# A change to a kernel

A Trainium2 kernel in Tile. Each change is traced through the code before it is run; then its result is given, and at the end why.

## The inputs

From the reference program:

~~~python
D_MODEL = 1024
BATCH = 1
SEQ = 512
DEPTH = 2
GRID_W = 64
CTX_LEN = 256
N_EVEN = (DEPTH + 1) // 2
N_ODD = DEPTH // 2
H_A = 4
DK_A = 128
DV_A = 128
H_B = 4
DK_B = 64
DV_B = 128
CONV_W = 3
CHUNK = 32
MIX_W = H_A * DV_A + H_B * DV_B
N_HEADS_C = 8
N_KV_C = 2
GROUP_C = N_HEADS_C // N_KV_C
HEAD_DIM = 128
AXIS_DIM = HEAD_DIM // 2
Q_BLOCK = 128
ROPE_THETA = 10000.0
D_QKV_C = (N_HEADS_C + 2 * N_KV_C) * HEAD_DIM
D_FF = ((8 * D_MODEL // 3 + 255) // 256) * 256
AB_SPLIT = (H_A * DK_A, H_A * DV_A, H_A * DV_A, H_A * DK_A, H_A * DK_A,
            2 * H_B * DK_B, H_B * DV_B, H_B * DV_B, 4 * H_B)
D_AB_IN = sum(AB_SPLIT)
kernel_name = "hybrid_hgrn2_mlstm_gqa_prefix_dit"
_drawn_inputs = setup_inputs
def setup_inputs(seed: int = 0) -> dict:
    key = jax.random.key(seed)
    ks = jax.random.split(key, 20)
    f32 = jnp.float32
    def nrm(k, shape, s):
        return jax.random.normal(k, shape, f32) * s
    ig_b = nrm(ks[11], (N_EVEN, 2, H_B), 0.01)
    fg_b = jnp.linspace(3.0, 6.0, H_B, dtype=f32) + nrm(ks[12], (N_EVEN, 2, H_B), 0.01)
    return {
        "x": nrm(ks[0], (BATCH, SEQ, D_MODEL), 1.0),
        "c": nrm(ks[1], (BATCH, D_MODEL), 1.0),
        "ctx": nrm(ks[2], (BATCH, CTX_LEN, D_MODEL), 1.0),
        "c_ctx": nrm(ks[3], (D_MODEL,), 1.0),
        "ada_w": nrm(ks[4], (DEPTH, D_MODEL, 6 * D_MODEL), 0.5 * D_MODEL ** -0.5),
        "ada_b": nrm(ks[5], (DEPTH, 6 * D_MODEL), 0.02),
        "norm_g": 1.0 + nrm(ks[6], (DEPTH, 4, D_MODEL), 0.02),
        "ffn_w_in": nrm(ks[7], (DEPTH, D_MODEL, 2 * D_FF), D_MODEL ** -0.5),
        "ffn_w_out": nrm(ks[8], (DEPTH, D_FF, D_MODEL), D_FF ** -0.5),
        "ab_w_in": nrm(ks[9], (N_EVEN, D_MODEL, D_AB_IN), D_MODEL ** -0.5),
        "ab_conv": nrm(ks[10], (N_EVEN, CONV_W, 2 * H_B * DK_B), CONV_W ** -0.5),
        "ab_gate_b": jnp.stack([ig_b, fg_b], axis=2).reshape(N_EVEN, 4, H_B),
        "hgrn_lb": nrm(ks[13], (2, DEPTH + 1, H_A * DK_A), 0.1),
        "ab_out_g": 1.0 + nrm(ks[14], (N_EVEN, MIX_W), 0.02),
        "ab_w_out": nrm(ks[15], (N_EVEN, MIX_W, D_MODEL), MIX_W ** -0.5),
        "attn_w_qkv": nrm(ks[16], (N_ODD, D_MODEL, D_QKV_C), D_MODEL ** -0.5),
        "attn_qk_g": 1.0 + nrm(ks[17], (N_ODD, 2, HEAD_DIM), 0.02),
        "attn_w_out": nrm(ks[18], (N_ODD, N_HEADS_C * HEAD_DIM, D_MODEL), (N_HEADS_C * HEAD_DIM) ** -0.5),
    }
def setup_inputs(seed=0):
    import zlib
    import numpy as np
    out = dict(_drawn_inputs(seed))
    spreads = {}
    factors = {'norm_g': 2.846, 'hgrn_lb': 5.124, 'ab_out_g': 8.0, 'attn_qk_g': 8.0}
    for name, (base, spread) in spreads.items():
        noise = np.random.default_rng([zlib.crc32(name.encode()), seed]).standard_normal(out[name].shape)
        drawn = base * np.exp(spread * noise) if base else spread * noise
        out[name] = __import__('jax').numpy.asarray(drawn.astype(out[name].dtype))
    for name, factor in factors.items():
        out[name] = (out[name] * factor).astype(out[name].dtype)
    return out
~~~

## The kernel

This version passes the check below. Parts that the changes do not touch are left out, as marked.

~~~python
from contextlib import ExitStack
import numpy as np
import concourse.bass as bass
import concourse.tile as tile
from concourse import mybir
from concourse._compat import with_exitstack
F32 = mybir.dt.float32
F32R = mybir.dt.float32r
BF16 = mybir.dt.bfloat16
I32 = mybir.dt.int32
AF = mybir.ActivationFunctionType
ALU = mybir.AluOpType
AX = mybir.AxisListType
PSUM = bass.MemoryType.PSUM
DRAM = bass.MemoryType.DRAM
P = 128
D = 1024
KD = D // P
CTX = 256
LAT = 512
T = CTX + LAT
NT = T // P
DFF = 2816
NF = DFF // P
EPS = 1e-6
WB = 6
RB = 3
EB = 3
NPJ = 10
NT3 = 9
GRID_W = 64
STEPS = (1, 1, 2, 3, 4)
L1D = 2
QB = 3
PRB = 3
TD = 2
MD = 4
ALL = slice(256, 1024)
C_ID, C_MF, C_MR, C_DF, C_DR, C_RST = 0, 128, 256, 384, 512, 640
C_W = 640 + T
C_NF, C_NR, C_I2 = C_W, C_W + 128, C_W + 256
C_ALL = C_I2 + 64
def shape_constants():
    s = np.arange(P)[:, None]
    t = np.arange(P)[None, :]
    same = (s // 32) == (t // 32)
    c = np.zeros((P, C_ALL), np.float32)
    c[:, C_ID:C_ID + P] = s == t
    c[:, C_MF:C_MF + P] = s <= t
    c[:, C_MR:C_MR + P] = s >= t
    c[:, C_DF:C_DF + P] = same & (s <= t)
    c[:, C_DR:C_DR + P] = same & (s >= t)
    c[:, C_NF:C_NF + P] = np.where(s <= t, 0.0, -1e30)
    c[:, C_NR:C_NR + P] = np.where(s >= t, 0.0, -1e30)
    c[:, C_I2:C_I2 + 64] = (s % 64) == np.arange(64)[None, :]
    c[:, C_RST:C_RST + T] = (np.arange(T) % 32 != 0)[None, :]
    pos = np.arange(LAT)
    inv = np.power(np.float32(10000.0), -np.arange(0, 64, 2, dtype=np.float32) / np.float32(64)).astype(np.float32)
    ang = np.stack([(pos // GRID_W).astype(np.float32)[:, None] * inv,
                    (pos % GRID_W).astype(np.float32)[:, None] * inv], axis=1)
    cos, sin = np.cos(ang), np.sin(ang)
    cosf = np.concatenate([cos, cos], axis=-1).reshape(LAT, P)
    sinf = np.concatenate([-sin, sin], axis=-1).reshape(LAT, P)
    rope = np.stack([cosf, sinf], axis=0).astype(np.float32)
    return c, rope
SB = 1
SA = (0, 0)
SC = 3
SD = 2
L1E = 3
PI = 3
FB = "3sTSTsTSTT" + "aasAASbsbBSBccCC" * 3 + "aaAAbbBBccCC"
A0 = (2, 2, 2)
A1 = (3, 3, 2)
A2 = (2, 1, 2)
VL, QF, OT = 3, 2, (0, 7, 9, 11)
YC = 704
HALVES = ((slice(0, 512),) * 2, (slice(512, 1024),) * 2)
class Net:
    def __init__(self, ctx, tc, ins, out, dbg=None):
        self.ctx, self.tc, self.nc = ctx, tc, tc.nc
        self.i, self.out = ins, out
        self.dbg_out = dbg or {}
        self.n = 0
    def nm(self, s):
        self.n += 1
        return f"{s}_{self.n}"
    def dbg(self, name, ap, sl=None):
        if name in self.dbg_out:
            dst = self.dbg_out[name]
            self.nc.sync.dma_start(dst if sl is None else dst[sl], ap)
    def pool(self, ctx, name, bufs=1, space=None):
        kw = {"reuse_waits": "tile"} if space is None else {"space": space}
        return ctx.enter_context(self.tc.tile_pool(name=name, bufs=bufs, **kw))
    def psa(self):
        return self.ps_a.tile([P, 1024], F32, tag="psa", name=self.nm("psa"))
    def psb(self):
        return self.ps_b.tile([P, 512], F32, tag="psb", name=self.nm("psb"))
    def psc(self):
        return self.ps_c.tile([P, 512], F32, tag="psc", name=self.nm("psc"))
    def wload(self, src, m, n):
        raw = self.wpool.tile([P, m, n], F32, tag="raw", name=self.nm("raw"), bufs=RB)
        self.nc.sync.dma_start(raw, src)
        return raw
    def wsplit(self, dst_pool, tag, src, m, n, scale=None, bufs=None, raw=None):
        nc = self.nc
        if raw is None:
            raw = self.wload(src, m, n)
        hi = dst_pool.tile([P, m, n], F32R, tag=tag, name=self.nm("wh"), bufs=bufs)
        lo = dst_pool.tile([P, m, n], F32R, tag=tag, name=self.nm("wl"), bufs=bufs)
        if scale is None:
            nc.scalar.copy(hi, raw)
            nc.vector.tensor_tensor(lo, raw, hi.bitcast(F32), ALU.subtract)
        else:
            nc.scalar.activation(hi, raw, AF.Copy, scale=scale)
            nc.vector.scalar_tensor_tensor(
                lo.rearrange("p m n -> p (m n)"), raw.rearrange("p m n -> p (m n)"), scale,
                hi.bitcast(F32).rearrange("p m n -> p (m n)"), ALU.mult, ALU.subtract)
        return hi, lo
    def w_main(self, src, m, n, scale=None):
        return self.wsplit(self.wpool, "w", src, m, n, scale, bufs=WB)
    def w_ext(self, src, m, n, scale=None):
        return self.wsplit(self.xpool, "wx", src, m, n, scale, bufs=self.xbufs)
    def w_more(self, src, m, n, scale=None):
        return self.wsplit(self.ypool, "wy", src, m, n, scale, bufs=2)
    def cols(self, w2d, c0, n=P):
        return w2d[:, c0:c0 + n].rearrange("(k p) n -> p k n", p=P)
    SEG = ((256, 0, 256), (512, 256, 512))
    def proj_t(self, ps, wh, wl, hh, hl, segs=SEG, nk=KD):
        mm = self.nc.tensor.matmul
        if len(segs) > 1 and max(n for _, _, n in segs) == 256:
            for sg in segs:
                self.proj_t(ps, wh, wl, hh, hl, (sg,), nk)
            return
        for k in range(nk):
            for st, movs in ((wh, (hh, hl)), (wl, (hh,))):
                for mi, mv in enumerate(movs):
                    first = k == 0 and st is wh and mi == 0
                    last = k == nk - 1 and st is wl
                    for o, t0, n in segs:
                        mm(ps[:, o:o + n], st[:, k, :], mv[:, k, t0:t0 + n], start=first, stop=last)
    def natural_w(self, w2d, c0, ext=None):
        return [(ext[q] if ext else self.w_main)(w2d[q * 512:(q + 1) * 512, c0:c0 + 256].rearrange("(k p) n -> p k n", p=P), 4, 256)
                for q in range(2)]
    def proj_n(self, ws, hT, pair):
        mm = self.nc.tensor.matmul
        ps = self.psa()
        hh, hl = hT
        for t in range(2):
            o = ps[:, t * 512:t * 512 + 256]
            t0 = (2 * pair + t) * P
            for k in range(KD):
                wh, wl = ws[k // 4]
                for j, (a, b) in enumerate(((hh, wh), (hh, wl), (hl, wh))):
                    mm(o, a[:, k, t0:t0 + P], b[:, k % 4, :], start=k == 0 and j == 0, stop=k == KD - 1 and j == 2)
        return ps.rearrange("p (t n) -> p t n", t=2)[:, :, 0:256]
    def rstd(self, ms, n):
        nc = self.nc
        e = self.small.tile([P, n], F32, tag=f"e{n}", name=self.nm("e"), bufs=3)
        r = self.small.tile([P, n], F32, tag=f"r{n}", name=self.nm("r"), bufs=4)
        nc.vector.tensor_scalar(e, ms, EPS, None, ALU.add)
        self.powered = nc.gpsimd.tensor_tensor(r, e, self.mhalf[:, :n], ALU.pow).ins
        return r
    def row_rstd(self, x_ap, junk):
        ms = self.small.tile([P, 1], F32, tag="ms", name=self.nm("ms"), bufs=4)
        self.squared = self.nc.scalar.activation(junk, x_ap, AF.Square, scale=1.0 / 32.0, accum_out=ms).ins
        return self.rstd(ms, 1)
    def setup(self):
        nc, ctx, i = self.nc, self.ctx, self.i
        self.const = self.pool(ctx, "const")
        self.small = self.pool(ctx, "small", 2)
        self.wpool = self.pool(ctx, "wpool")
        self.hpool = self.pool(ctx, "hpool")
        self.dram = self.pool(ctx, "dram", 1, DRAM)
# ... lines 175 to 177 left out
        self.ident = self.const.tile([P, P], F32, name="ident")
        self.ident_r = self.const.tile([P, P], F32R, name="ident_r")
        self.mhalf = self.const.tile([P, 8], F32, name="mhalf")
        nc.gpsimd.memset(self.mhalf, -0.5)
        warm = self.small.tile([P, 8], F32, tag="warm", name="warm", bufs=1)
        nc.scalar.activation(warm, self.mhalf, AF.Sigmoid)
        self.par = self.const.tile([P, 124], F32, name="par")
        self.ab = self.const.tile([P, 2, 4, 2, KD], F32, name="ab")
        self.sil = self.const.tile([P, KD, 32], F32, name="sil")
        self.lb = self.const.tile([P, 8], F32, name="lb")
        self.oml = self.const.tile([P, 8], F32, name="oml")
        nc.vector.memset(self.sil, 0.0)
        self.pick = self.const.tile([P, 2, 32], F32, name="pick")
# ... lines 191 to 193 left out
    def constants(self):
        nc, work = self.nc, self.work
        self.cst = work.tile([P, C_W - P], F32, tag="cst", name="cst", bufs=1)
        self.neg_r = [work.tile([P, P], F32R, tag=f"neg{d}", name=f"neg{d}", bufs=1) for d in range(2)]
        self.i2_r = work.tile([P, 64], F32R, tag="i2", name="i2_r", bufs=1)
        self.selp = work.tile([P, 4, P], F32R, tag="selp", name="selp", bufs=1)
        nc.sync.dma_start(self.cst, self.i["cst"][:, P:C_W])
        st = self.wpool.tile([P, 1024], F32, tag="raw", name="cst2", bufs=RB)
# ... lines 202 to 219 left out
    def params(self):
        nc = self.nc
        ps = self.psb()
        nc.tensor.transpose(ps[:, :16], self.prow[:16, 0:P], self.ident[:16, :16])
        nc.vector.tensor_copy(self.par[:, :16], ps[:, :16])
        sg = self.small.tile([P, 16], F32, tag="sg16", name="sg16")
        nc.scalar.activation(sg, self.par[:, 0:16], AF.Sigmoid)
        nc.vector.tensor_tensor(self.sil[:, :, 0:2].rearrange("p k v -> p v k"),
                                self.par[:, 0:16].rearrange("p (v k) -> p v k", k=KD),
                                sg.rearrange("p (v k) -> p v k", k=KD), ALU.mult)
    def lower_bounds(self):
        nc = self.nc
        lbv = self.par[:, 80:104].rearrange("p (d j h) -> p d j h", j=3, h=4)
        mx = self.small.tile([P, 2, 4], F32, tag="lbm", name="lbm")
        nc.vector.tensor_tensor(mx, lbv[:, :, 0], lbv[:, :, 1], ALU.max)
        nc.vector.tensor_tensor(mx, mx, lbv[:, :, 2], ALU.max)
        ex = self.small.tile([P, 3, 2, 4], F32, tag="lbe", name="lbe")
        for j in range(3):
            nc.vector.tensor_tensor(ex[:, j], lbv[:, :, j], mx, ALU.subtract)
        nc.scalar.activation(ex, ex, AF.Exp)
        sm = self.small.tile([P, 2, 4], F32, tag="lbs", name="lbs")
# ... lines 241 to 245 left out
    def ada_bias(self, l, kind):
        bias = self.small.tile([P, 256], F32, tag="adab", name=self.nm("adab"), bufs=1)
        self.nc.gpsimd.memset(bias, 0.0)
        for v in range(2):
            self.nc.gpsimd.dma_start(bias.rearrange("(j r) c -> j r c", r=32)[:, v, :],
                                     self.i["ada_b"][l, kind * D:(kind + 1) * D].rearrange("(j c) -> j c", c=256))
        return bias
    def ada(self, l, kind, pool=None):
# ... lines 254 to 257 left out
        acc = None if pool is None else [pool.tile([P, D], F32, tag="res", name=self.nm("acc"), bufs=4) for _ in vs]
        for k in range(KD):
            w = self.wpool.tile([P, 1024], F32, tag="raw", name=self.nm("adaw"), bufs=RB)
# ... lines 261 to 278 left out
        a = self.small.tile([P, 256], F32, tag="adas", name=self.nm("adas"), bufs=1)
        nc.vector.tensor_tensor(a, ps[:, 0:256], bias, ALU.add)
        if kind in (2, 5):
            ni = 1 if kind == 2 else 3
            gn = self.small.tile([P, 256], F32, tag="adab", name=self.nm("adag"), bufs=1)
# ... lines 284 to 288 left out
            dr = self.dram.tile([2, 1024], F32, name=self.nm(f"gate{l}{kind}"))
# ... lines 290 to 294 left out
        yield
        pt = self.psb()
        for q in range(2):
            nc.tensor.transpose(pt[:, q * P:(q + 1) * P], a[:, q * P:(q + 1) * P], self.ident)
        tv = pt[:, 0:256].rearrange("p (q j r) -> p j q r", j=4, r=32)
        slot, ni = {0: (1, 0), 1: (0, 0), 3: (3, 2), 4: (2, 2)}[kind]
        for v in range(2):
# ... lines 302 to 308 left out
    def gate_tile(self, pool, l, which, v):
        g = pool.tile([P, D], F32, tag="G", name=self.nm("G"), bufs=1)
        self.nc.gpsimd.dma_start(g, self.gates[(l, which)][v:v + 1, :].broadcast_to([P, D]))
        return g
    def new_h(self):
        h = self.hpool.tile([P, KD, T], F32R, tag="h", name=self.nm("hh"), bufs=2)
        l = self.hpool.tile([P, KD, T], F32R, tag="h", name=self.nm("hl"), bufs=2)
        return h, l
    def modulate_pair(self, l, kind, pair, xn, hT, c0=None):
# ... lines 318 to 321 left out
        for k2 in range(KD // 2):
# ... lines 323 to 328 left out
            m = self.small.tile([P, 2, 256], F32, tag="et", name=self.nm("mod"), bufs=EB)
# ... lines 330 to 334 left out
            nc.vector.tensor_copy(ho, m)
            nc.vector.tensor_tensor(hl[:, 2 * k2:2 * k2 + 2, c0:c0 + 256], m, ho.bitcast(F32), ALU.subtract)
    def x_rows(self, i):
        if i < 2:
            return self.i["ctx"][0, i * P:(i + 1) * P, :]
        return self.i["x"][0, (i - 2) * P:(i - 1) * P, :]
    def begin(self, opool, pool, res):
# ... lines 342 to 345 left out
        raw = opool.tile([P, NT, D], F32, tag="oall", name="xraw", bufs=1)
        self.prow = self.wpool.tile([P, 1024], F32, tag="raw", name="prow", bufs=RB)
# ... lines 348 to 353 left out
        for i in range(NT):
            nc.sync.dma_start(raw[:, i, :], self.x_rows(i))
        rooms = [lambda: self.t3("ada0", (P, 3, 256))] * 9 + [lambda: self.v4("ada0", (P, 3, 256))] * 4
        rooms += [lambda d=d: self.work.tile([P, 3, 256], F32, tag=f"at{d}", name=self.nm("ada0"), bufs=1) for d in range(2)]
        rooms += rooms[:9]
        aw, early = [], []
        def ada_load():
            j, shift = divmod(len(aw), 2)
            aw.append([])
            for k0, n in ((0, 3), (3, 3), (6, 2)):
                t = rooms.pop(0)()
                c0 = (1 - shift) * D + j * 256
                nc.sync.dma_start(t[:, 0:n, :], ada_w[k0 * P:(k0 + n) * P, c0:c0 + 256]
                                  .rearrange("(k p) n -> p k n", p=P))
                aw[-1] += [t[:, q, :] for q in range(n)]
        ada_load()
        early.append(self.wload(self.cols(w2, 1536), KD, P))
        ada_load()
        early.append(self.wload(self.cols(w2, 2048), KD, P))
        ada_load()
        ada_load()
        for i in range(NT):
            junk = self.small.tile([P, D], BF16, tag="et", name=self.nm("junk"), bufs=EB)
            r = self.row_rstd(raw[:, i, :], junk)
            cv = nc.vector.tensor_scalar(raw[:, i, :], raw[:, i, :], r, None, ALU.mult)
            if i == PI:
                with ExitStack() as cx:
                    self.behind(cx, [cv.ins, self.squared])
                    self.params()
        b0 = self.small.tile([P, 2 * KD], F32, tag="b0", name="b0", bufs=1)
        pick = self.small.tile([P, 2], F32, tag="pick4", name="pick4", bufs=1)
        with ExitStack() as cx:
            self.behind(cx, [cv.ins])
            ps = self.psb()
            nc.tensor.transpose(ps[:, :80], self.prow[:80, P:2 * P], self.ident[:80, :80])
            nc.vector.tensor_copy(self.par[:, 16:80], ps[:, :64])
            nc.vector.tensor_copy(b0[:, 0:KD], ps[:, 64:64 + KD])
            nc.vector.tensor_scalar(b0[:, KD:], ps[:, 64 + KD:80], 1.0, None, ALU.add)
            nc.vector.tensor_reduce(pick, self.ident.rearrange("p (g r) -> p r g", r=32)[:, 0:2, :], AX.X, ALU.add)
        early.append(self.wload(self.cols(w2, 0), KD, P))
        ada_load()
        xt = [pool.tile([P, T], F32, tag="pj", name=self.nm("xt"), bufs=self.npj) for _ in range(KD)]
        z = {}
        n = dict.fromkeys("TsSaAbBcC", 0)
        def turn(dst, k, i):
            return nc.tensor.transpose(dst, raw[:, i, k * P:(k + 1) * P], self.ident).ins
        def wsplit(d, insts):
            with ExitStack() as cy:
                self.behind(cy, insts)
                early[d] = self.wsplit(self.wpool, "w", None, KD, P, bufs=WB, raw=early[d])
        def modulate(k):
            t = xt[k]
            for v, sl in ((1, slice(0, CTX)), (0, slice(CTX, T))):
                nc.vector.tensor_scalar(t[:, sl], t[:, sl], self.ab[:, 0, 0, v, k:k + 1], self.ab[:, 0, 1, v, k:k + 1],
                                        ALU.mult, ALU.add)
            ca = nc.scalar.copy(hh[:, k, :], t)
            cv = nc.vector.tensor_tensor(hl[:, k, :], t, hh[:, k, :].bitcast(F32), ALU.subtract)
            self.begun = [ca.ins, cv.ins]
        last = None
        for what in FB:
            with ExitStack() as cx:
                self.behind(cx, [last] if last else [])
                if what == "3":
                    pa = [self.psa()[:, ALL] for _ in range(2)]
                    pt = [self.psb()[:, :384] for _ in range(2)]
                    for i in range(NT):
                        for j in range(2):
                            turn(pa[j][:, i * P:(i + 1) * P], j, i)
                        last = turn(pt[i // 3][:, i % 3 * P:i % 3 * P + P], 2, i)
                    wsplit(0, [])
                    nc.vector.tensor_copy(xt[0], pa[0])
                    nc.scalar.copy(xt[1], pa[1])
                    nc.scalar.copy(xt[2][:, 0:384], pt[0])
                    nc.scalar.copy(xt[2][:, 384:T], pt[1])
                elif what == "T":
                    k = 3 + n["T"]
                    pt = [self.psb()[:, :384] for _ in range(2)]
                    for i in range(NT):
                        last = turn(pt[i // 3][:, i % 3 * P:i % 3 * P + P], k, i)
                    nc.scalar.copy(xt[k][:, 0:384], pt[0])
                    nc.vector.tensor_copy(xt[k][:, 384:T], pt[1])
                elif what == "s":
                    w = aw[n["s"]]
                    pc = self.psc()
                    for k in range(KD):
                        g = k % 4
                        last = mm(pc[32 * g:32 * g + 32, 0:256], self.sil[:, k, :], w[k], start=k < 4, stop=k >= 4).ins
                    a = self.small.tile([P, 256], F32, tag="adas", name=self.nm("adas"), bufs=1)
                    nc.vector.tensor_copy(a, pc[:, 0:256])
                    if len(aw) < KD:
                        ada_load()
                elif what == "S":
                    j, shift = divmod(n["S"], 2)
                    o = [pc[:, 256 + 2 * q:258 + 2 * q] for q in range(2)]
                    for q in range(2):
                        last = mm(o[q], a[:, q * P:(q + 1) * P], pick, start=True, stop=True).ins
                    for q in range(2):
                        k = 2 * j + q
                        if shift:
                            nc.vector.tensor_scalar(self.ab[:, 0, 1, :, k], o[q], b0[:, k:k + 1], None, ALU.add)
                        else:
                            nc.vector.scalar_tensor_tensor(
                                self.ab[:, 0, 0, :, k], o[q], b0[:, KD + k:KD + k + 1],
                                self.par[:, 16 + k:17 + k].broadcast_to([P, 2]), ALU.add, ALU.mult)
                    if shift:
                        for q in range(2):
                            modulate(2 * j + q)
                        if j == 0:
                            wsplit(1, self.begun)
                            wsplit(2, [])
                else:
                    lo = what in "ABC"
                    d = "abc".index(what.lower())
                    k = n[what]
                    if d not in z:
                        z[d] = [self.psb()[:, 0:w] for _, _, w in self.SEG] if d == 2 else self.psa()
                    wh, wl = early[d]
                    for j, (st, mv) in enumerate(((wh, hl),) if lo else ((wh, hh), (wl, hh))):
                        for q, (o, t0, w) in enumerate(self.SEG):
                            dst = z[d][q] if d == 2 else z[d][:, o:o + w]
                            last = mm(dst, st[:, k, :], mv[:, k, t0:t0 + w], start=k == 0 and j == 0 and not lo,
                                      stop=k == KD - 1 and lo).ins
                if what in n:
                    n[what] += 1
        with ExitStack() as cx:
            self.behind(cx, self.begun)
            for d in range(2):
                res[d] = self.gates_of(z[d])
            res["q"] = self.pj("q")
            for q, (_, t0, w) in enumerate(self.SEG):
                nc.scalar.copy(res["q"][:, t0:t0 + w], z[2][q])
    def behind(self, cx, insts):
        for r in insts:
            cx.enter_context(self.tc.issue_after(r))
    def proj_chunk(self, c0):
        wh, wl = self.w_main(self.cols(self.i["ab_w_in"][0], c0), KD, P)
        ps = self.psa()
        self.proj_t(ps, wh, wl, *self.hT)
        return ps
    def pj(self, n, shape=(P, T), dt=F32):
        return self.work.tile(list(shape), dt, tag="pj", name=self.nm(n), bufs=self.npj)
    def t3(self, n, shape=(P, T), dt=F32):
        return self.work.tile(list(shape), dt, tag="t3", name=self.nm(n), bufs=self.nt3)
    def v4(self, n, shape):
        return self.work.tile(list(shape), F32, tag="v4", name=self.nm(n), bufs=4)
    def gates_of(self, z):
        sp, sn = self.pj("sp"), self.pj("sn")
        self.nc.scalar.activation(sp, z[:, ALL], AF.Sigmoid)
        self.nc.scalar.activation(sn, z[:, ALL], AF.Sigmoid, scale=-1.0)
        return sp, sn
    def hgrn_proj(self, h, res):
        nc = self.nc
        for d in range(2):
            z = self.proj_chunk(1536 + d * 512 + h * P)
            res[d] = self.gates_of(z)
            yield
        qp = self.proj_chunk(h * P)
        q = self.pj("q")
        nc.scalar.copy(q, qp[:, ALL])
        res["q"] = q
    def project_v(self, c0, g, dst):
        ws = self.natural_w(self.i["ab_w_in"][0], c0 + g * 256)
        for pair in range(3):
            ps = self.proj_n(ws, self.hT, pair)
            for hh in range(2):
                self.nc.scalar.copy(dst(pair, 2 * g + hh), ps[:, :, hh * P:(hh + 1) * P])
    def gate_heads(self, g, ws):
        nc = self.nc
        for pair in range(3):
            ps = self.proj_n(ws, self.hT, pair)
            sg = self.t3("sg", (P, 2, 256))
            nc.scalar.activation(sg, ps, AF.Sigmoid)
            o = self.oall[:, 2 * pair:2 * pair + 2, g * 256:(g + 1) * 256]
            if g < 2:
                nc.vector.tensor_tensor(o, o, ps, ALU.mult)
            nc.vector.tensor_tensor(o, o, sg, ALU.mult)
    def norm_head(self, head):
        nc = self.nc
        o = self.oall[:, :, head * P:(head + 1) * P]
        sq = self.t3("sq", (P, NT, P))
        nc.scalar.activation(sq, o, AF.Square, scale=float(P) ** -0.5)
        ms = self.small.tile([P, NT], F32, tag="ms6", name=self.nm("ms6"), bufs=2)
        nc.vector.tensor_reduce(ms, sq, AX.X, ALU.add)
        r = self.rstd(ms, NT)
        nc.vector.tensor_tensor(o, o, r.unsqueeze(2).broadcast_to([P, NT, P]), ALU.mult)
    def hgrn_scan(self, h, pr):
# ... lines 540 to 544 left out
        for d in range(2):
# ... lines 546 to 558 left out
            nc.vector.tensor_tensor(bm.rearrange("p (c t) -> p c t", t=32), bv,
                                    bv[:, :, mid:mid + 1].broadcast_to([P, 24, 32]), ALU.subtract)
            qe1 = t3("qe1")
            nc.scalar.activation(qe1, bm, AF.Exp)
# ... lines 563 to 568 left out
            dec = self.small.tile([P, 24], F32, tag="dec", name=self.nm("dec"), bufs=2)
# ... lines 570 to 572 left out
            nc.vector.tensor_tensor(ke2.rearrange("p (c t) -> p c t", t=32),
                                    bv[:, :, last:last + 1].broadcast_to([P, 24, 32]), bv, ALU.subtract)
            nc.scalar.activation(ke2, ke2, AF.Exp)
            nc.vector.scalar_tensor_tensor(ke2, sn, oml, ke2, ALU.mult, ALU.mult)
            dv = dec.rearrange("p (i c) -> p i c", c=4)
            pre = self.small.tile([P, NT, 4], F32, tag="pre", name=self.nm("pre"), bufs=2)
            suf = self.small.tile([P, NT, 4], F32, tag="suf", name=self.nm("suf"), bufs=2)
            s64 = self.small.tile([P, NT, 4], F32, tag="s64", name=self.nm("s64"), bufs=2)
            dt = self.small.tile([P, NT], F32, tag="dt", name=self.nm("dt"), bufs=2)
# ... lines 582 to 594 left out
            def c32(ap):
                return ap.rearrange("p (c t) -> p c t", t=32)
            def bc(s):
                return s.rearrange("p i c -> p (i c)").unsqueeze(2).broadcast_to([P, 24, 32])
# ... lines 599 to 612 left out
            for g in range(2):
                pk = self.psb()
                for j in range(3):
                    i = 3 * g + j
                    nc.tensor.transpose(pk[:, j * P:(j + 1) * P], k128[:, i * P:(i + 1) * P], self.ident)
                nc.scalar.copy(kn[:, g * 384:(g + 1) * 384], pk[:, :384])
            order = [0, 1, 2, 3, 4, 5] if d == 0 else [1, 0, 5, 4, 3, 2]
            st = t3("st", (P, NT, P))
# ... lines 621 to 661 left out
        for g in range(2):
            po = self.psb()
            for j in range(3):
# ... lines 665 to 670 left out
                for n, (a, v) in enumerate(seq):
                    nc.tensor.matmul(po[:, j * P:(j + 1) * P], a, v, start=n == 0, stop=n == len(seq) - 1)
            nc.scalar.copy(self.oall[:, 3 * g:3 * g + 3, h * P:(h + 1) * P],
                           po[:, :384].rearrange("p (j t) -> p j t", t=P))
    def mixer0(self, opool, pr):
        nc = self.nc
        self.oall = opool.tile([P, NT, D], F32, tag="oall", name="oall", bufs=1)
        self.at = []
        for d in range(2):
            t = self.work.tile([P, NT, P], F32, tag=f"at{d}", name=f"at{d}", bufs=1)
            with ExitStack() as cx:
                self.behind(cx, self.begun)
                nc.vector.memset(t, 0.0)
            self.at.append(t)
        bg = self.background((0, 2), (0, 3), (0, 4))
        self.va, self.vb = {}, {}
        def v_group(c0, g, store, width):
            for h in (2 * g, 2 * g + 1):
                store[h] = self.v4("v", (P, NT, width))
                if width > P:
                    nc.gpsimd.memset(store[h][:, :, P:width], 1.0)
            self.project_v(c0, g, lambda pair, h: store[h][:, 2 * pair:2 * pair + 2, 0:P])
        with ExitStack() as cx:
            self.behind(cx, self.begun)
            v_group(512, 0, self.va, P)
        for h in range(4):
# ... lines 697 to 729 left out
    def background(self, *chunks, pool=None):
        for l, ch in chunks:
            yield from self.ada(l, ch, pool=pool)
    def steps(self, gen, n):
        for _ in range(n):
            if next(gen, self) is self:
                break
    def mlstm_gates(self):
        nc = self.nc
        raw = self.small.tile([P, KD, 16], F32, tag="graw", name="graw", bufs=1)
        nc.gpsimd.dma_start(raw, self.cols(self.i["ab_w_in"][0], 4096, 16))
        gh = self.wpool.tile([P, KD, P], F32R, tag="w", name="gwh", bufs=WB)
        gl = self.wpool.tile([P, KD, P], F32R, tag="w", name="gwl", bufs=WB)
        nc.gpsimd.memset(gh.bitcast(F32), 0.0)
        nc.gpsimd.memset(gl.bitcast(F32), 0.0)
        gb = self.small.tile([P, 1], F32, tag="gb", name="gb", bufs=1)
        nc.vector.memset(gb, 0.0)
        for g, o in enumerate((0, 64, 32, 96)):
            nc.scalar.copy(gh[:, :, o:o + 4], raw[:, :, g * 4:g * 4 + 4])
            nc.vector.tensor_tensor(gl[:, :, o:o + 4], raw[:, :, g * 4:g * 4 + 4],
                                    gh[:, :, o:o + 4].bitcast(F32), ALU.subtract)
            nc.gpsimd.dma_start(gb[o:o + 4, :], self.i["ab_gate_b"][0, g:g + 1, :].rearrange("o h -> h o"))
        ps = self.psa()
        self.proj_t(ps, gh, gl, *self.hT)
        def row(n, parts=64):
            return self.t3(n, (parts, T))
# ... lines 756 to 762 left out
        nc.scalar.activation(lf, lf, AF.Ln, bias=1.0)
        nc.vector.scalar_tensor_tensor(lf, z, 0.0, lf, ALU.min, ALU.subtract)
        m = row("m")
        f, r = slice(0, 32), slice(32, 64)
# ... lines 767 to 772 left out
        ones = self.small.tile([64, P], F32, tag="mones", name="mones", bufs=1)
# ... lines 774 to 779 left out
        def sm(n):
            return self.small.tile([64, NT], F32, tag=n, name=self.nm(n), bufs=1)
# ... lines 782 to 793 left out
        cf = row("cf", parts=P)
        nc.vector.tensor_tensor(cf[0:64, :], ig, bl, ALU.subtract)
        nc.scalar.activation(cf[64:128, :], m, AF.Exp, scale=-1.0)
        self.gnat = self.small.tile([P, NT, 2, 2, 4], F32, tag="gnat", name="gnat", bufs=1)
        for g in range(2):
            pt = self.psb()
            for j in range(3):
                i = 3 * g + j
                nc.tensor.transpose(pt[:, j * P:(j + 1) * P], cf[:, i * P:(i + 1) * P], self.ident)
            nc.vector.tensor_copy(
                self.gnat[:, 3 * g:3 * g + 3].rearrange("p i w d h -> p (i w d) h"),
                pt[:, :384].rearrange("p (x r) -> p x r", r=32)[:, :, 0:4])
        R = m
        nc.vector.tensor_tensor(R, bl, m, ALU.subtract)
        def stack(n, src, width=T):
            s = self.pj(n, (P, width), F32R)
            nc.scalar.copy(s[0:64, :], src)
            nc.vector.tensor_tensor(s[64:128, :], src, s[0:64, :].bitcast(F32), ALU.subtract)
            return s
        self.rst = stack("rst", R)
# ... lines 814 to 819 left out
        wk = self.t3("wk", (64, 262 + LAT))
        nc.vector.tensor_tensor(wk[:, 0:6], bt, mn, ALU.subtract)
        bm = sm("bm")
        nc.vector.tensor_copy(bm, wk[:, 0:6])
# ... lines 824 to 829 left out
    def mlstm_qk(self, blk):
# ... lines 831 to 833 left out
        for c in (0, 257, 258, 771):
            nc.vector.memset(z[:, c:c + 1], 0.0)
        nc.scalar.copy(z[:, 1:257], ps[:, 256:512])
        nc.scalar.copy(z[:, 259:771], ps[:, 512:1024])
        y = self.t3("y", (P, T + 4))
        def wc(w):
            return self.par[:, 104 + w * 4 + blk:105 + w * 4 + blk]
# ... lines 841 to 850 left out
    def mlstm_pair(self, p):
# ... lines 852 to 854 left out
        for d in range(2):
# ... lines 856 to 858 left out
            dec = self.small.tile([P, NT], F32, tag="mdec", name=self.nm("mdec"), bufs=2)
# ... lines 860 to 865 left out
            for g in range(2):
# ... lines 867 to 872 left out
                nc.vector.tensor_tensor(ks[:, cs], k[:, cs], pk[:, n - 384:n], ALU.mult)
                pt = self.psb()
                for j in range(3):
                    i = 3 * g + j
                    nc.tensor.transpose(pt[:, j * P:(j + 1) * P], ks[:, i * P:(i + 1) * P], self.ident)
                nc.scalar.copy(kn[:, cs], pt[:, :384])
            order = [0, 1, 2, 3, 4, 5] if d == 0 else [1, 0, 5, 4, 3, 2]
            st = self.t3("mst", (P, NT, 129))
# ... lines 881 to 898 left out
        for hh in range(2):
            h = 2 * p + hh
            rows = slice(64 * hh, 64 * hh + 64)
            for g in range(2):
# ... lines 903 to 908 left out
                for d in range(2):
# ... lines 910 to 915 left out
                    et = self.small.tile([P, 384], F32, tag="et", name=self.nm("et"), bufs=EB)
# ... lines 917 to 930 left out
                    dn = self.small.tile([P, 3], F32, tag="dn", name=self.nm("dn"), bufs=3)
# ... lines 932 to 938 left out
                    else:
                        tmp = self.small.tile([P, 3, P], F32, tag="et", name=self.nm("otmp"), bufs=EB)
                        nc.vector.tensor_tensor(tmp, ov[:, :, 0:128], dnb, ALU.mult)
                        nc.vector.tensor_tensor(dst, dst, tmp, ALU.add)
    def residual(self, y, x1, res, G, pool, spill=None, yg=None, eng=None, junk="junk", late=False):
        nc = self.nc
        junk = pool.tile([P, D], BF16, tag=junk, name=self.nm("junk"), bufs=1)
# ... lines 946 to 951 left out
        def end(before=None):
            with ExitStack() as cx:
                self.behind(cx, before or [])
                nc.vector.scalar_tensor_tensor(x1, yg, r, res, ALU.mult, ALU.add)
            if spill is not None:
                nc.sync.dma_start(spill, x1)
# ... lines 958 to 961 left out
    def unit_norm(self, x1, res):
        r = self.row_rstd(x1, res)
        self.nc.vector.tensor_scalar(res, x1, r, None, ALU.mult)
    def after(self, n, fn):
        self.later.append([n, fn])
    def deferred(self, n=1):
        for _ in range(n):
            todo = self.later
            self.later = []
            for it in todo:
                it[0] -= 1
                if it[0] > 0:
                    self.later.append(it)
                else:
                    it[1]()
    def mixer0_out(self, pool):
# ... lines 978 to 984 left out
        def transposed(i):
            o = self.oall[:, i, :]
            oh = pool.tile([P, KD, P], F32R, tag="ot", name=self.nm("oh"), bufs=4)
            ol = pool.tile([P, KD, P], F32R, tag="ot", name=self.nm("ol"), bufs=4)
            for h2 in range(2):
                pt = self.psb()
                for j in range(4):
                    k = 4 * h2 + j
                    nc.tensor.transpose(pt[:, j * P:(j + 1) * P], o[:, k * P:(k + 1) * P], self.ident)
                v = pt.rearrange("p (j t) -> p j t", t=P)
                nc.scalar.copy(oh[:, 4 * h2:4 * h2 + 4, :], v)
                nc.vector.tensor_tensor(ol[:, 4 * h2:4 * h2 + 4, :], v, oh[:, 4 * h2:4 * h2 + 4, :].bitcast(F32),
                                        ALU.subtract)
            return oh, ol
        xn = {}
        G = None
        nxt = transposed(0)
        for i in range(NT):
# ... lines 1003 to 1005 left out
            if i in (0, 2):
                G = self.gate_tile(pool, 0, 1, 1 if i == 0 else 0)
            self.deferred()
            res = pool.tile([P, D], F32, tag="res", name=self.nm("res"), bufs=3)
# ... lines 1010 to 1018 left out
    def out_mm(self, y, ops, halves=HALVES):
        mm = self.nc.tensor.matmul
        n = len(ops)
        for k, (ah, al, wh, wl) in enumerate(ops):
            for st, mvs in ((ah, (wh, wl)), (al, (wh,))):
                for mi, mv in enumerate(mvs):
                    first = k == 0 and st is ah and mi == 0
                    last = k == n - 1 and st is al
                    for s, o in halves:
                        mm(y[:, o], st, mv[:, s], start=first, stop=last)
    def last_tile(self, ops, ya, res, G, pool, dst):
        nc = self.nc
        yg = [self.small.tile([P, 512], F32, tag="et", name=self.nm("yg"), bufs=EB) for _ in range(2)]
        junk = pool.tile([P, D], BF16, tag="fsg", name=self.nm("junk"), bufs=1)
        ms = self.small.tile([P, 2], F32, tag="ms2", name="ms2", bufs=1)
        for hf in range(2):
# ... lines 1035 to 1039 left out
            (nc.vector if hf else nc.gpsimd).tensor_tensor(yg[hf], ya[:, s], G[:, s], ALU.mult)
        self.added = [nc.vector.tensor_tensor(ms[:, 0:1], ms[:, 0:1], ms[:, 1:2], ALU.add).ins]
        r = self.rstd(ms[:, 0:1], 1)
        self.deferred()
# ... lines 1044 to 1047 left out
    def ffn(self, l, hT, tiles, pool, emit, yacc, bg=iter(())):
# ... lines 1049 to 1061 left out
        def half_w(c, n):
            return (self.w_more if (c, n) == (1, 1) else self.w_main)(self.cols(win, n * DFF + c * P), KD, P)
        def halves(c):
            both = self.psa() if lat_only else None
            for n in range(2):
                yield ahead.pop((c, n), None) or half_w(c, n), both[:, n * 512:(n + 1) * 512] if lat_only else self.psa()
        ahead = {(c, n): half_w(c, n) for c in range(2) for n in range(2)}
        def products(bi, gt, wo):
# ... lines 1070 to 1072 left out
            for ti, i in enumerate(tiles):
# ... lines 1074 to 1076 left out
                if l and last_block and ti == len(tiles) - 1:
                    res = pool.tile([P, D], F32, tag="res", name=self.nm("res"), bufs=4)
# ... lines 1079 to 1083 left out
                if bi == 0:
                    nc.scalar.copy(ya, y)
                else:
                    self.added = [nc.vector.tensor_tensor(ya, ya, y, ALU.add).ins]
                if last_block:
                    self.deferred()
                    res = pool.tile([P, D], F32, tag="res", name=self.nm("res"), bufs=4)
                    nc.sync.dma_start(res, self.x1[i])
                    if i in (0, 2):
                        G = self.gate_tile(pool, l, 2, 1 if i == 0 else 0)
                    yg = pool.tile([P, D], F32, tag="yg", name=self.nm("yg"), bufs=1)
                    self.residual(ya, ya, res, G, pool, emit(i, None), yg, None if l else YC, "fsg", ti < len(tiles) - 1)
                    emit(i, res, ya)
        G = None
# ... lines 1098 to 1105 left out
        for bi, blk in enumerate(blocks):
            gt = []
            wo = []
            for c in blk:
# ... lines 1110 to 1117 left out
                sg = pool.tile([P, ntok], F32, tag="fsg", name=self.nm("fsg"), bufs=1)
                nc.scalar.activation(sg, pg[0][:, sl], AF.Silu)
                nc.vector.tensor_tensor(sg, sg, pg[1][:, sl], ALU.mult)
                gh = pool.tile([P, ntok], F32R, tag="gt", name=self.nm("gh"), bufs=8)
                gl = pool.tile([P, ntok], F32R, tag="gt", name=self.nm("gl"), bufs=8)
                nc.scalar.copy(gh, sg)
                nc.vector.tensor_tensor(gl, sg, gh.bitcast(F32), ALU.subtract)
                gt.append((gh, gl))
                wo.append(self.w_ext(wout[c * P:(c + 1) * P, :].unsqueeze(1), 1, D))
# ... lines 1127 to 1130 left out
    def rope_tables(self, pool, qpool):
        nc = self.nc
        rp = pool.tile([P, 2, 4, P], F32, tag="rp", name="rp", bufs=1)
        nc.gpsimd.dma_start(rp, self.i["rope"].rearrange("s (i p) d -> p s i d", p=P))
        g = self.qkg
        gs = pool.tile([P, 2, P], F32, tag="qkgs", name="qkgs", bufs=1)
# ... lines 1137 to 1142 left out
        for w in range(2):
            home = pool if w else qpool
            cg = home.tile([P, 4, P], F32, tag=f"cg{w}", name=f"cg{w}", bufs=1)
            sg = home.tile([P, 4, P], F32, tag=f"sg{w}", name=f"sg{w}", bufs=1)
# ... lines 1147 to 1152 left out
    def qk_norm(self, ps, pool, early):
        nc = self.nc
        sq = self.small.tile([P, 4, P], F32, tag="et", name=self.nm("qsq"), bufs=EB)
        nc.scalar.activation(sq.rearrange("p (t h) d -> p t (h d)", t=2), ps, AF.Square, scale=float(P) ** -0.5)
        if early:
            qn = pool.tile([P, 4, P], F32, tag="qn", name=self.nm("qn"), bufs=QB)
            nc.scalar.copy(qn.rearrange("p (t h) d -> p t (h d)", t=2), ps)
        ms = self.small.tile([P, 4], F32, tag="msq", name=self.nm("msq"), bufs=3)
        nc.vector.tensor_reduce(ms, sq, AX.X, ALU.add)
# ... lines 1162 to 1165 left out
        qn = pool.tile([P, 4, P], F32, tag="qn", name=self.nm("qn"), bufs=QB)
# ... lines 1167 to 1170 left out
    def rope(self, qn, w, ti):
        nc = self.nc
        cg, sg = self.rtab[w]
        rot = self.small.tile([P, 4, P], F32, tag="et", name=self.nm("rot"), bufs=EB)
# ... lines 1175 to 1184 left out
    def to_t(self, src, dh, dl, h0, c0):
        nc = self.nc
        pt = self.psb()
        for t in range(2):
            for h in range(2):
                nc.tensor.transpose(pt[:, h * 256 + t * P:h * 256 + (t + 1) * P], src[:, 2 * t + h, :], self.ident)
        v = pt.rearrange("p (h c) -> p h c", h=2)
        o = dh[:, h0:h0 + 2, c0:c0 + 256]
        nc.scalar.copy(o, v)
        nc.vector.tensor_tensor(dl[:, h0:h0 + 2, c0:c0 + 256], v, o.bitcast(F32), ALU.subtract)
    def mixer1(self, hT, qpool):
        nc = self.nc
        w2 = self.i["attn_w_qkv"][0]
        qh = qpool.tile([P, 8, LAT], F32R, tag="qh", name="qh", bufs=1)
        ql = qpool.tile([P, 8, LAT], F32R, tag="ql", name="ql", bufs=1)
        with ExitStack() as cx:
            kp = self.pool(cx, "kvp")
            kh = kp.tile([P, 2, T], F32R, tag="kh", name="kh", bufs=1)
            kl = kp.tile([P, 2, T], F32R, tag="kl", name="kl", bufs=1)
            vh = kp.tile([P, NT, 256], F32R, tag="vh", name="vh", bufs=1)
            vl = kp.tile([P, NT, 256], F32R, tag="vl", name="vl", bufs=1)
            tp = self.pool(cx, "l1q")
            ws = {}
            def unit(kind, c0, pair):
# ... lines 1209 to 1211 left out
                if kind == "v":
                    o = vh[:, 2 * pair:2 * pair + 2, :]
                    nc.scalar.copy(o, ps)
                    nc.vector.tensor_tensor(vl[:, 2 * pair:2 * pair + 2, :], ps, o.bitcast(F32), ALU.subtract)
                    self.deferred()
                    return
# ... lines 1218 to 1227 left out
            with ExitStack() as cy:
# ... lines 1229 to 1232 left out
                self.qkg = tmp.tile([P, 2, P], F32, tag="qkg", name="qkg", bufs=1)
# ... lines 1234 to 1249 left out
    def attend(self, qh, ql, kh, kl, vh, vl, other):
        nc = self.nc
        mm = nc.tensor.matmul
        with ExitStack() as cx:
            tp = self.pool(cx, "l1a")
            def scores(h, qt):
                kv = h // 4
# ... lines 1257 to 1263 left out
                mx = self.small.tile([P, 1], F32, tag="mx", name=self.nm("mx"), bufs=3)
                nc.vector.tensor_reduce(mx, s[:, ALL], AX.X, ALU.max, negate=True)
                pr = tp.tile([P, T], F32, tag="pr", name=self.nm("pr"), bufs=PRB)
                sm = self.small.tile([P, 1], F32, tag="sm", name=self.nm("sm"), bufs=3)
# ... lines 1268 to 1271 left out
            def turned(pr, pth, ptl, q2):
                for half in range(2):
                    tpz = self.psb()
                    for j in range(3):
                        st_ = 3 * half + j
                        nc.tensor.transpose(tpz[:, j * P:(j + 1) * P], pr[:, st_ * P:(st_ + 1) * P], self.ident)
                    v = tpz[:, :384].rearrange("p (j t) -> p j t", t=P)
                    o = pth[:, 3 * half:3 * half + 3, q2 * P:(q2 + 1) * P]
                    nc.scalar.copy(o, v)
                    nc.vector.tensor_tensor(ptl[:, 3 * half:3 * half + 3, q2 * P:(q2 + 1) * P], v,
                                            o.bitcast(F32), ALU.subtract)
            def mix(h, qp, pth, ptl):
                kv = h // 4
                po = self.psc()
                vs = slice(kv * P, (kv + 1) * P)
                for st_ in range(NT):
                    for n, (a, b) in enumerate(((vh, pth), (vh, ptl), (vl, pth))):
                        mm(po[:, :256], a[:, st_, vs], b[:, st_, :], start=st_ == 0 and n == 0,
                           stop=st_ == NT - 1 and n == 2)
                cs = slice(qp * 256, (qp + 1) * 256)
                nc.scalar.copy(qh[:, h, cs], po[:, :256])
                nc.vector.tensor_tensor(ql[:, h, cs], po[:, :256], qh[:, h, cs].bitcast(F32), ALU.subtract)
            queue = []
            for h in range(8):
                for qp in range(2):
                    pth = tp.tile([P, NT, 256], F32R, tag="pt", name=self.nm("pth"), bufs=4)
                    ptl = tp.tile([P, NT, 256], F32R, tag="pt", name=self.nm("ptl"), bufs=4)
# ... lines 1299 to 1313 left out
    def mixer1_out(self, oT, pool, hT):
# ... lines 1315 to 1317 left out
        G = self.gate_tile(pool, 1, 1, 0)
# ... lines 1319 to 1323 left out
        for i in range(2, NT):
# ... lines 1325 to 1328 left out
            res = pool.tile([P, D], F32, tag="res", name=self.nm("res"), bufs=2)
            nc.sync.dma_start(res, self.x2[i])
            x1 = pool.tile([P, D], F32, tag="x1", name=self.nm("x1"), bufs=2)
# ... lines 1332 to 1338 left out
    def run(self):
# ... lines 1340 to 1342 left out
        self.x1 = [self.dram.tile([P, D], F32, name=f"x1_{i}") for i in range(NT)]
        self.x2 = [self.dram.tile([P, D], F32, name=f"x2_{i}") for i in range(NT)]
        with ExitStack() as m0:
            opool = self.pool(m0, "opool")
            with ExitStack() as m1:
# ... lines 1348 to 1350 left out
                self.begin(opool, self.work, head0)
                with ExitStack() as cx:
                    self.behind(cx, self.begun)
                    self.constants()
                    self.lower_bounds()
                self.dbg("h", self.hT[0].bitcast(F32))
                self.dbg("hlo", self.hT[1].bitcast(F32))
                with ExitStack() as cx:
                    self.behind(cx, [self.powered])
                    self.mixer0(opool, head0)
            with ExitStack() as m4:
# ... lines 1362 to 1368 left out
        with ExitStack() as m5:
# ... lines 1370 to 1374 left out
            def emit(i, res, x1=None):
                if res is None:
                    return self.x2[i] if i >= 2 else None
                xn[i] = res
                self.after(1, lambda: self.unit_norm(x1, res))
                if i % 2 == 1:
                    self.after(A1[i // 2], lambda: self.modulate_pair(1, 0, i // 2, [xn[i - 1], xn[i]], h1))
            yacc = fp.tile([P, NT, D], F32, tag="yacc", name="yacc0", bufs=1)
            self.ffn(0, hT, range(NT), fp, emit, yacc, self.background((0, 5), (1, 0), (1, 1), (1, 2), (1, 3), (1, 4), (1, 5), pool=fp))
        with ExitStack() as m6:
# ... lines 1385 to 1387 left out
            hh = self.hpool.tile([P, KD, LAT], F32R, tag="h", name="h1h", bufs=2)
            hl = self.hpool.tile([P, KD, LAT], F32R, tag="h", name="h1l", bufs=2)
# ... lines 1390 to 1393 left out
        with ExitStack() as m7:
            op = self.pool(m7, "ffn1")
            self.xpool, self.xbufs = op, 6
            def emit1(i, res, x1=None):
                return self.out[0, (i - 2) * P:(i - 1) * P, :] if res is None else None
            yacc = op.tile([P, 4, D], F32, tag="yacc", name="yacc1", bufs=1)
            self.ffn(1, (hh, hl), range(2, NT), op, emit1, yacc)
@with_exitstack
def net_kernel(ctx: ExitStack, tc: tile.TileContext, ins, out, dbg=None):
    Net(ctx, tc, ins, out, dbg).run()
_INS = ["x", "c", "ctx", "c_ctx", "ada_w", "ada_b", "norm_g", "ffn_w_in", "ffn_w_out", "ab_w_in", "ab_conv",
        "ab_gate_b", "hgrn_lb", "ab_out_g", "ab_w_out", "attn_w_qkv", "attn_qk_g", "attn_w_out"]
_OUT = ((1, LAT, D), "float32")
def kernel(**inputs):
# ... lines 1408 to 1415 left out
    for name, a in given.items():
        arrays[f"in_{name}_dram"] = a
        aps[name] = nc.dram_tensor(f"in_{name}_dram", a.shape, mybir.dt.from_np(a.dtype), kind="ExternalInput").ap()
    out = nc.dram_tensor("out_0_dram", _OUT[0], mybir.dt.from_np(np.dtype(_OUT[1])), kind="ExternalOutput").ap()
# ... lines 1420 to 1424 left out
~~~

## The check

Each version is built for the chip and then run in the instruction-level simulator with its race detector on. The run must end, and the outputs must be finite and agree with the reference within bounds. A version can fail by a data race, a semaphore race, a deadlock, NaN or inf, wrong values, a read of memory that it has not written, or a refusal by the build. The simulator fills memory that was never written with NaN and refuses most reads of bytes that still belong to an earlier tile. Tile gives a tile its slot at its first write; tiles of one tag take their slots in the order in which the code first writes them, while other ready work may be reordered; a deadlock over slots is found when the kernel is built.

## Change 1, to the kernel above

~~~diff
--- before.py
+++ after.py
@@ -69,7 +69,8 @@
 SD = 2
 L1E = 3
 PI = 3
-FB = "3sTSTsTSTT" + "aasAASbsbBSBccCC" * 3 + "aaAAbbBBccCC"
+FB = "3sTSsTST" + "aaAATsbTsbBSBccCC" + "aasAASbsbBSBccCC" * 2 + "aaAAbbBBccCC"
+TE = 6
 A0 = (2, 2, 2)
 A1 = (3, 3, 2)
 A2 = (2, 1, 2)
@@ -109,8 +110,8 @@
         hi = dst_pool.tile([P, m, n], F32R, tag=tag, name=self.nm("wh"), bufs=bufs)
         lo = dst_pool.tile([P, m, n], F32R, tag=tag, name=self.nm("wl"), bufs=bufs)
         if scale is None:
-            nc.scalar.copy(hi, raw)
-            nc.vector.tensor_tensor(lo, raw, hi.bitcast(F32), ALU.subtract)
+            self.split = [nc.scalar.copy(hi, raw).ins,
+                          nc.vector.tensor_tensor(lo, raw, hi.bitcast(F32), ALU.subtract).ins]
         else:
             nc.scalar.activation(hi, raw, AF.Copy, scale=scale)
             nc.vector.scalar_tensor_tensor(
@@ -420,8 +421,8 @@
                         for j in range(2):
                             turn(pa[j][:, i * P:(i + 1) * P], j, i)
                         last = turn(pt[i // 3][:, i % 3 * P:i % 3 * P + P], 2, i)
-                    wsplit(0, [])
-                    nc.vector.tensor_copy(xt[0], pa[0])
+                    wsplit(0, [nc.vector.tensor_copy(xt[0], pa[0]).ins])
+                    self.behind(cx, self.split)
                     nc.scalar.copy(xt[1], pa[1])
                     nc.scalar.copy(xt[2][:, 0:384], pt[0])
                     nc.scalar.copy(xt[2][:, 384:T], pt[1])
@@ -431,7 +432,7 @@
                     for i in range(NT):
                         last = turn(pt[i // 3][:, i % 3 * P:i % 3 * P + P], k, i)
                     nc.scalar.copy(xt[k][:, 0:384], pt[0])
-                    nc.vector.tensor_copy(xt[k][:, 384:T], pt[1])
+                    (nc.scalar.copy if k < TE else nc.vector.tensor_copy)(xt[k][:, 384:T], pt[1])
                 elif what == "s":
                     w = aw[n["s"]]
                     pc = self.psc()
~~~

### Trace

1. The diff, hunk by hunk.
   - `FB` becomes `"3sTSsTST" + "aaAATsbTsbBSBccCC" + "aasAASbsbBSBccCC" * 2 + "aaAAbbBBccCC"`. This reorders the transposes (`psb`, `xt`, tag `pj`), the ada steps (`psc`, `adas`, `aw`) and the projection matmuls (`psa`, `psb`, `hh`, `hl`). `TE = 6` is new.
   - `wsplit` records `self.split`, the scalar copy and the vector subtract.
   - In `"3"`, `wsplit(0, ...)` is issued after the vector copy into `xt[0]`, and `self.behind(cx, self.split)` covers the later copies.
   - In `"T"`, the second half of `xt[k]` is copied by ScalarE for k < 6 and by VectorE otherwise.

2. Letters of the old `FB`. The head `3sTSTsTSTT` has s=2, S=2, T=5. Each of three blocks `a a s A A S b s b B S B c c C C` has s=2, S=2, a=A=b=B=c=C=2. The tail adds two of each projection letter. Totals are s=8, S=8, T=5, and 8 of each projection letter. These agree with KD = 8, with `k = 3 + n["T"]` giving 3 to 7, and with four values of j times two values of `shift`.

3. Letters of the new `FB`. The head `3 s T S s T S T` has s=2, S=2, T=3. The first block spells a a A A T s b T s b B S B c c C C, with s=2, T=2 and S=1. Two old blocks give s=4, S=4. Totals are s=8, T=5, S=7. Projection letters are 8 each: 2 + 4 + 2. Is the missing capital S compensated anywhere? `j, shift = divmod(n["S"], 2)` counts only the S letters that run, and `modulate` is called only under `if shift:` in that branch. Nothing printed makes up the eighth.

4. The S steps by hand, new order.
   - S number 0: j=0, shift=0, using `a` from `aw[0]`. Scale columns for k=0,1.
   - S number 1: j=0, shift=1, using `aw[1]`. Then `modulate(0)` and `modulate(1)` write `hh[:, 0:2, :]` and `hl[:, 0:2, :]`.
   - First block: s number 2 makes `pc` and `a` from `aw[2]`, b runs, T runs, then s number 3 rebinds `pc` and `a` to `aw[3]`. Nothing reads the earlier `a`.
   - S number 2: j=1, shift=0, but `a` holds `aw[3]`, which `ada_load` fetched from `c0 = (1 - shift) * D + j * 256` with shift=1. The scale of k=2,3 is built from the shift columns. No `modulate` runs, since shift is 0.
   
   The scale data is therefore already wrong, independently of what follows.

5. Who writes `hh[:, 2, :]` before its first read? The first block's a, A, b, B, c, C run at k=0 and 1, which S number 1 wrote. The second block opens with `aa`, at k=2 and 3: `mm(dst, st[:, k, :], mv[:, k, t0:t0 + w], ...)` with `(wh, hh), (wl, hh)`. The first writer of k=2 is `modulate(2)`, called from S number 3, which is the S after `aasAA`. So four a matmuls per k and the two A steps read `hh` and `hl` at k=2,3 ahead of their writer in program order. The later write cannot precede the read: a read traced first makes the write wait for it. In the old order, S number 3 stood in the first block before its last B, ahead of the second block's `aa`.

6. Could k=2,3 hold other legitimate data? The printed writers of `hh` and `hl` in `begin` are the two lines of `modulate`, `nc.scalar.copy(hh[:, k, :], t)` and the subtract into `hl`. The tile comes from `hpool`, a pool opened in `setup`, and nothing printed uses tag `h` earlier. Parts of `begin` are left out, including where `hh` is bound; no printed line initialises the tile. The simulator fills unwritten bytes with NaN.

7. The last trip. S number 6, the last, is j=3, shift=0, in the third old-style block. S number 7 never comes, so `modulate(6)` and `modulate(7)` never run. The tail `aaAAbbBBccCC` reads k=6 and 7 of both tiles, which have no writer before or after in `begin`. Every schedule meets this, so reordering offers no escape.

8. Loads. `ada_load` is called five times before the loop, and three of the eight s letters load again while `len(aw) < KD`. That takes 8 × 3 = 24 rooms, against 9 + 4 + 2 + 9 = 24. Each s indexes `aw[n["s"]]`, 0 to 7, and every entry exists when used: at s number 3, `len(aw)` is 8. This place closes.

9. Slots for the moved T. Both moved T steps precede the first c, so the two `psb` tiles that `z[2]` holds until after the loop are not yet taken. `z[0]` takes a `psa` tile after the copies of `"3"`, and `z[1]` follows; `pa` was released by its copies. `xt[6]` and `xt[7]` still write `pj` in index order, ahead of `gates_of`. The unread third `a`, tag `adas` with one slot, has the copy as its only accessor and releases after it. No slot cycle appears.

10. The `"3"` ordering. `wsplit(0, [copy.ins])` places the subtract after the `xt[0]` copy on VectorE; `self.split` then places the ScalarE copies after the `hi` copy. `hi` needs only `early[0]`, which a DMA loaded, so no edge points backward. `self.split` is set on the `scale is None` path, and `early` passes no scale. The edges close.

11. The `"T"` engine choice. k=3,4,5 go to `nc.scalar.copy` from PSUM into fp32 SBUF, k=6,7 to VectorE. The Trainium skill's PSUM page lets both engines read PSUM, and the two halves sit in different `psb` tiles. Legal.

12. Weighing. The scale mix-up at S number 2 would by itself give finite wrong values. Ahead of any output comparison, TensorE reads `hh[:, 2, :]`, which nothing has written, and later k=6,7, which nothing ever writes. Any NaN would have its origin in the unwritten read. The forecast is failure by a read of never-written memory, with NaN as the other label for the same event.

Verdict before the run: it reads memory that it has not written, or goes out of bounds (chance of passing: 3 in 100).

### Result

The version read memory that it had not written, or went out of bounds.

~~~text
RuntimeError: Attempt to read data for sbuf tensor hh_1_112 (id: 16) accessed memory that's uninitialized
~~~

## Trying a fix

Steps 3 to 5 found this fault: the message's uninitialized tensor `hh_1_112` is the `hh` whose columns k=2,3 the second block's `aa` reads first. The repair must supply the eighth `S`, between the first block's two `s`, while `pc` and `a` still belong to `aw[2]`.

~~~diff
--- before.py
+++ after.py
@@ -70,5 +70,5 @@
 L1E = 3
 PI = 3
-FB = "3sTSsTST" + "aaAATsbTsbBSBccCC" + "aasAASbsbBSBccCC" * 2 + "aaAAbbBBccCC"
+FB = "3sTSsTST" + "aaAATsbTSsbBSBccCC" + "aasAASbsbBSBccCC" * 2 + "aaAAbbBBccCC"
 TE = 6
 A0 = (2, 2, 2)
~~~

Every `s` now has its `S` before the next `s`. `modulate` writes k=2,3 in the first block, 4,5 in the second and 6,7 in the third, each ahead of its readers, and every `xt[k]` is filled earlier. Load rooms stay at 24 and `adas` tiles are released in order. What remains is a fault that the first one hid, or a new one in the left-out slot counts; neither looks likely. Chance of passing: 91 in 100.

The patched version passed the check.

The run confirms that the one inserted `S` cures the fault; the patched version was not run on a chip. The letter orders `S` number 2 ahead of the next `s`, which its data needs, and gives up no part of the change. The hunks with `TE` and `self.split` passed together with this `FB`, so neither is proven alone. The slot counts in left-out lines stay unread.

## Why change 1 failed

The code sets the rule: an `S` takes its place from `divmod(n["S"], 2)` but its data from whatever `a` and `pc` the last `s` bound, so each `S` must run before the next `s`. Only an odd-numbered one calls `modulate`. The old `FB` kept eight such pairs and put each `modulate(k)` ahead of the first letter that reads k.

A chip would give wrong results (not run): the matmuls would take stale bytes, and the scale of k=2 and 3 would come from shift columns.

The trace in hindsight. The forecast was right, by the real cause. Step 5 decided it, on the count of steps 3 and 4. One detail is false: step 7 puts `S` number 6 in a third old-style block, but the new `FB` has only two of them; it stands in the second, which is the third block in all. What step 7 concludes about k=6 and 7 holds.

The wrong scale of step 4 is absent from the patched version, where `S` number 2 follows `s` number 2. Step 6 left open who binds `hh` in unprinted lines of `begin`; the message settles that bytes of it were uninitialized at a read. Step 9's PSUM slot claims rest on buffer counts in left-out lines. The patched version keeps the other hunks and passes, which agrees with steps 9, 10 and 11.

To carry over. When a schedule string like `FB` is reordered, count every letter against the old string, then walk it to see that each `S` comes after its own `s` and before the next `s`, and that `modulate(k)` precedes the first projection letter that reads k.
